# A change to a kernel

A Trainium2 kernel in raw Bass. Each change is traced through the code before it is run; then its result is given, and at the end why.

## The inputs

From the reference program:

~~~python
D_MODEL = 1024
BATCH = 1
SEQ = 128
DEPTH = 2
DEC_BATCH = 1
DEC_SEQ = 512
PAST_LEN = 128
GRID_W = 64
D_MIX = D_MODEL
D_ATTN = D_MIX // 2
D_CONV = D_MIX - D_ATTN
N_HEADS = 4
HEAD_DIM = D_ATTN // (2 * N_HEADS)
V_DIM = 2 * HEAD_DIM
CONV_W = 3
D_FF = 2816
ROPE_BASE = 10000.0
EPS = 1e-6
Q_BLOCK = 128
N_MOD = 6
D_IN = 3 * D_ATTN + 3 * D_CONV
SPLITS = (D_ATTN, 2 * D_ATTN, 3 * D_ATTN, 3 * D_ATTN + D_CONV, 3 * D_ATTN + 2 * D_CONV)
kernel_name = 'hybrid_diffattn_shortconv_dit_step'
_drawn_inputs = setup_inputs
def setup_inputs(seed: int = 0) -> dict:
    key = jax.random.key(seed)
    ks = jax.random.split(key, 24)
    f32 = jnp.float32
    nrm = lambda k, shape, s: jax.random.normal(k, shape, f32) * s
    return {
        'x_prompt': nrm(ks[0], (BATCH, SEQ, D_MODEL), 1.0),
        'x_sample': nrm(ks[1], (DEC_BATCH, DEC_SEQ, D_MODEL), 1.0),
        'cache_k': nrm(ks[2], (DEC_BATCH, DEPTH, PAST_LEN, N_HEADS, 2, HEAD_DIM), 1.0),
        'cache_v': nrm(ks[3], (DEC_BATCH, DEPTH, PAST_LEN, N_HEADS, V_DIM), 1.0),
        'c': nrm(ks[4], (DEC_BATCH, D_MODEL), 1.0),
        'c_ctx': nrm(ks[5], (D_MODEL,), 1.0),
        'w_mod': nrm(ks[6], (DEPTH, D_MODEL, N_MOD * D_MODEL), D_MODEL ** -0.5),
        'b_mod': nrm(ks[7], (DEPTH, N_MOD * D_MODEL), 0.02),
        'norm1_g': 1.0 + nrm(ks[8], (DEPTH, D_MODEL), 0.02),
        'w_in': nrm(ks[9], (DEPTH, D_MODEL, D_IN), D_MODEL ** -0.5),
        'q_norm_g': 1.0 + nrm(ks[10], (DEPTH, HEAD_DIM), 0.02),
        'k_norm_g': 1.0 + nrm(ks[11], (DEPTH, HEAD_DIM), 0.02),
        'lambda_q1': nrm(ks[12], (DEPTH, HEAD_DIM), 0.1),
        'lambda_k1': nrm(ks[13], (DEPTH, HEAD_DIM), 0.1),
        'lambda_q2': nrm(ks[14], (DEPTH, HEAD_DIM), 0.1),
        'lambda_k2': nrm(ks[15], (DEPTH, HEAD_DIM), 0.1),
        'subln_g': 1.0 + nrm(ks[16], (DEPTH, V_DIM), 0.02),
        'conv_w': nrm(ks[17], (DEPTH, CONV_W, D_CONV), CONV_W ** -0.5),
        'conv_norm_g': 1.0 + nrm(ks[18], (DEPTH, D_CONV), 0.02),
        'w_out': nrm(ks[19], (DEPTH, D_MIX, D_MODEL), D_MIX ** -0.5),
        'norm2_g': 1.0 + nrm(ks[20], (DEPTH, D_MODEL), 0.02),
        'w_up': nrm(ks[21], (DEPTH, D_MODEL, 2 * D_FF), D_MODEL ** -0.5),
        'ffn_conv_w': nrm(ks[22], (DEPTH, CONV_W, 2 * D_FF), CONV_W ** -0.5),
        'w_down': nrm(ks[23], (DEPTH, D_FF, D_MODEL), D_FF ** -0.5),
    }
def setup_inputs(seed=0):
    import zlib
    import numpy as np
    out = dict(_drawn_inputs(seed))
    spreads = {}
    factors = {'norm1_g': 2.932,
     'q_norm_g': 8.0,
     'lambda_q1': 3.171,
     'lambda_q2': 4.166,
     'lambda_k2': 5.615,
     'subln_g': 6.35,
     'conv_norm_g': 5.401,
     'norm2_g': 3.163}
    for name, (base, spread) in spreads.items():
        noise = np.random.default_rng([zlib.crc32(name.encode()), seed]).standard_normal(out[name].shape)
        drawn = base * np.exp(spread * noise) if base else spread * noise
        out[name] = __import__('jax').numpy.asarray(drawn.astype(out[name].dtype))
    for name, factor in factors.items():
        out[name] = (out[name] * factor).astype(out[name].dtype)
    return out
~~~

## The kernel

This version passes the check below. Parts that the changes do not touch are left out, as marked.

~~~python
import math
from contextlib import ExitStack
import concourse.bass as bass
import numpy as np
from concourse import mybir
F32 = mybir.dt.float32
F32R = mybir.dt.float32r
ALU = mybir.AluOpType
ACT = mybir.ActivationFunctionType
AX = mybir.AxisListType
ds = bass.ds
P = 128
D = 1024
KT = D // P
DEPTH = 2
SEQ, DEC, PAST = 128, 512, 128
NH, HD, VD = 4, 64, 128
D_ATTN = D_CONV = 512
FF = 2816
NMOD = 6
# ... lines 21 to 23 left out
T = 644
HALF = T // 2
C_PROMPT, C_SAMPLE = 1, 130
TOK_TILES = [C_PROMPT] + [C_SAMPLE + P * i for i in range(DEC // P)]
NT = len(TOK_TILES)
PIECES = [(C_PROMPT, SEQ, 0, C_PROMPT, 0), (C_SAMPLE, HALF - C_SAMPLE, 0, C_SAMPLE, 1),
# ... lines 30 to 32 left out
B_RMS = [(5, 6), (5, 6), (3, 4)]
B_SUM, C_SUM = 6, 400
N_KEY = PAST + DEC
TILE_SEQ = [0] + [1] * (DEC // P)
K_PROMPT, K_PAST, K_SAMPLE = 0, SEQ, SEQ + PAST
UC = 256
SLOT = KT * UC
QC, KH = 512, KT // 2
# ... lines 41 to 46 left out
CHUNKS = [6, 6, 5, 5]
CH0 = [0, 6, 12, 17]
S_LAYER = N_GATE - N_CLASSIC
FIRST = 1
HELD = CLASSIC[1]
BLK = KH * P
DW = 2 * P
MOD_PRE = 8
MOD_LAYER = 24
MOD_RING = MOD_LAYER - 8
RAW_SLOT = (N_SPLIT + MOD_RING) // 2
RAW_PRE = 0
MOD_PRE_G, MOD_LAYER_G = MOD_PRE // 2, MOD_LAYER // 2
NORM1, MIXN = 2 * KT, 2 * 4
NORMED = NORM1 + MIXN
# ... lines 62 to 67 stand in the diff
    split = [("split", n) for n in range(N_SPLIT)]
    order = split[0:4]
# ... lines 70 to 93 left out
def down_banks(c, m):
    last = bank_set(s_gates(c)[-1])
# ... lines 96 to 124 left out
OT_BANKS = [2, 3, 4, 0, 1]
MOD_BANK = 7
# ... lines 127 to 132 stand in the diff
                norm2_g, w_up, ffn_conv_w, w_down, ident_in, rope_in, y_prompt, y_sample, new_k, new_v):
    ctx = ExitStack()
    with ctx:
        def sb(name, shape, dt=F32, scope=None):
            return (scope or ctx).enter_context(nc.sbuf_tensor(name, shape, dt))
        def sem(name):
            return ctx.enter_context(nc.semaphore(name))
        x = sb("x", [P, KT, T])
        raw_all = sb("raw_all", [P, 9 * BLK])
# ... lines 142 to 144 left out
        w_hi = sb("w_hi", [P, 2, SLOT], F32R)
        w_lo = sb("w_lo", [P, 2, SLOT], F32R)
# ... lines 147 to 154 left out
        junk = sb("junk", [P, VD])
        rope = sb("rope", [P, 2, 4, HD])
        vecs = sb("vecs", [P, DEPTH, V_N])
        modv = sb("modv", [P, NMOD, KT, 2])
        gain = sb("gain", [P, KT, 2])
        cT = sb("cT", [P, KT, QUAD])
        mod_row = sb("mod_row", [P, 2 * UC])
        qkg = sb("qkg", [P, 2, DEPTH, HD])
        neglam = sb("neglam", [P, DEPTH])
        lam_s = sb("lam_s", [P, 4])
        eps = sb("eps", [P, 1])
# ... lines 166 to 179 left out
        h_hi = sb("h_hi", [P, KT, T], F32R, scope=mix)
        h_lo = sb("h_lo", [P, KT, T], F32R, scope=mix)
# ... lines 182 to 185 left out
        rope_q = sb("rope_q", [P, 2, 2, 4, HD], scope=mix)
# ... lines 187 to 193 left out
        hn = sb("hn", [P, 4, T], scope=norm)
# ... lines 195 to 229 left out
        hfull = sb("hfull", [P, KT, T], scope=plain)
# ... lines 231 to 233 left out
        ps = ctx.enter_context(nc.psum_tensor("ps", [P, 8, 512], F32))
# ... lines 235 to 238 left out
        raw = raw_all[:, 0:2 * SLOT].rearrange("p (b n) -> p b n", b=2)
# ... lines 240 to 246 left out
        raw_full = [sem("raw_full0"), sem("raw_full1")]
        pre_full = [sem("pre_full%d" % u) for u in range(MOD_PRE)]
        hi_done = [sem("hi_done0"), sem("hi_done1")]
        split_full = [sem("split_full0"), sem("split_full1")]
        unit_done = [sem("unit_done0"), sem("unit_done1")]
        mod_used = sem("mod_used")
        row_read, modT_full, mod_ready = sem("row_read"), sem("modT_full"), sem("mod_ready")
        c_in, small_in, rows_in, rope_full, xp_in, kv_in, out_done = (
            sem(s) for s in ("c_in", "small_in", "rows_in", "rope_full", "xp_in", "kv_in", "out_done"))
        part_in = [sem("part_in0"), sem("part_in1")]
        part_hi, part_lo = sem("part_hi"), sem("part_lo")
# ... lines 258 to 268 left out
        diag_ready, rb_full = sem("diag_ready"), sem("rb_full")
        tmp_ready, hh_ready, h_ready = sem("tmp_ready"), sem("hh_ready"), sem("h_ready")
# ... lines 271 to 280 left out
        out_full = sem("out_full")
        xr_ready, hh2_ready, h2_ready, tsum_ready, thi_ready, t_ready = (
# ... lines 283 to 289 stand in the diff
        up_lo = [sem("up_lo%d" % i) for i in range(4)]
# ... lines 291 to 315 left out
        def _(sp):
# ... lines 317 to 352 left out
            for l in range(DEPTH):
                def free_of_split(n):
                    sp.wait_ge(split_full[n % 2], usable(l, n))
                def free_of_mod(k):
                    sp.wait_ge(mod_used, l * MOD_LAYER + (MOD_PRE + k))
# ... lines 358 to 384 left out
                def gap_second():
                    sp.wait_ge(mix_ready, MIXN * (l + 1))
                    for i in range(2):
                        layer, unit = mod_source(2 * GAP_A[l] + 2 + i)
                        sp.dma_start(mod_x[:, i, :].rearrange("p (t n) -> p t n", n=UC),
                                     w_mod_v[:, layer * KT:(layer + 1) * KT, unit * UC:(unit + 1) * UC]
                                     ).then_inc(modx_full, 16)
# ... lines 392 to 397 stand in the diff
                        free_of_split(j) if before == "split" else free_of_mod(j + 1)
                    kind, n = ORDER[l][r]
                    if l == 0 and r == 3:
                        sp.wait_ge(mod_used, 6)
                        first_mods(0, (0, 1))
                    elif l == 0 and r == 4:
                        sp.wait_ge(mod_used, 8)
# ... lines 405 to 466 left out
                def down_block(c, q):
                    last = s_gates(c)[-1]
                    if q == 0:
                        sp.wait_ge(up_lo[1], su(l, last) + 1)
                        for b in (2, 4, 5):
                            sp.wait_ge(sum_full[b], summed(l, last))
                    elif q == 1:
                        sp.wait_ge(up_lo[3], su(l, last) + 1)
                    else:
                        sp.wait_ge(dn_lo[q % 2], dq(l, c, q - 2) + 1)
                    k0 = l * (FF // P) + CH0[c]
                    sp.dma_start(raw[:, q % 2, 0:CHUNKS[c] * DW].rearrange("p (t n) -> p t n", n=DW),
                                 w_down_v[:, k0:k0 + CHUNKS[c], q * DW:(q + 1) * DW]).then_inc(dn_full[q % 2], 16)
# ... lines 480 to 497 left out
        def _(pool):
# ... lines 499 to 506 left out
                pool.dma_start(vrow[0:3 * V_FT - P, l, 2, :], fr[P:3 * V_FT, :]).then_inc(rows_in, 16)
# ... lines 508 to 513 stand in the diff
                if l:
                    pool.wait_ge(stat_full, 3 * l + 1)
# ... lines 516 to 519 left out
                pool.wait_ge(mod_used, MOD_LAYER * l + MOD_PRE + 4)
# ... lines 521 to 525 left out
                def add_block(dst, src, which):
                    pool.dma_start(raw_f[:, BLK * dst:BLK * (dst + 1)], raw_f[:, BLK * src:BLK * (src + 1)],
                                   accum_op=ALU.add).then_inc(sum_full[which], 16)
# ... lines 529 to 532 left out
                    add_block(b, a22, 1)
                pool.wait_ge(hi_done[1], l * SPLIT_SLOT + (G_U + 1) // 2 + 1)
# ... lines 535 to 540 stand in the diff
                    pool.wait_ge(blk_full[2], loaded(l, g, 2))
                    add_block(2, s1_block(g), 2)
# ... lines 543 to 561 left out
        def _(pe):
            mm = nc.tensor.matmul
            def gemm(out, b, kt, width, col, mov_hi, mov_lo):
                wh = w_hi[:, b, 0:kt * width].rearrange("p (t n) -> p t n", n=width)
                wl = w_lo[:, b, 0:kt * width].rearrange("p (t n) -> p t n", n=width)
                for k in range(kt):
                    mm(out, wh[:, k, col:col + P], mov_hi(k), start=k == 0, stop=False)
                    mm(out, wh[:, k, col:col + P], mov_lo(k), start=False, stop=False)
                    ins = mm(out, wl[:, k, col:col + P], mov_hi(k), start=False, stop=k == kt - 1)
                return ins
            def mod_sum(l, h, u, b, landed_at):
                if b == "x" or b == "t":
                    pe.wait_ge(modx_full if b == "x" else modt_full, 32 * (l + 1))
                    wu = (mod_x if b == "x" else mod_t)[:, u, :].rearrange("p (t n) -> p t n", n=UC)
                    if b == "t" and u == 0:
                        pe.wait_ge(mod_ready, MOD_LAYER_G * l + h + MOD_PRE_G)
# ... lines 578 to 584 stand in the diff
                        pe.wait_ge(mod_ready, h)
                    pe.wait_ge(pre_full[h + 4 * u], 32)
                    wu = pre_unit(h + 4 * u).rearrange("p (t n) -> p t n", n=UC)
                else:
                    pe.wait_ge(raw_full[b], landed_at)
                    wu = raw[:, b, :].rearrange("p (t n) -> p t n", n=UC)
                    if u == 0:
                        pe.wait_ge(mod_ready, MOD_LAYER_G * l + h + MOD_PRE_G)
# ... lines 593 to 599 stand in the diff
                if l is None:
# ... lines 601 to 613 stand in the diff
                        c0 = C_SUM + NT * last + t
                        ins = mm(ps[:, B_SUM, c0:c0 + 1], part[:, TOK_TILES[t]:TOK_TILES[t] + P], ones[:, 0:1],
                                 start=True, stop=True)
                ins.then_inc(stat_full, 1)
            def spread(l, which, t0=0, t1=NT):
                for t, off, n, h, p0 in TILE_CUTS:
                    if not t0 <= t < t1:
                        continue
                    if off == 0:
                        pe.wait_ge(diag_ready, 3 * NT * l + (NT * which + t + 1))
                    ins = mm(ps[:, B_RMS[which][h], p0:p0 + n], ones[:, :], diag[:, t * P + off:t * P + off + n],
                             start=True, stop=True)
                    if off + n == P:
                        ins.then_inc(rb_full, 1)
# ... lines 628 to 670 left out
            mm(ps[:, 1, 0:256], ones[0:1, :], brow[0:1, 512:768], start=True, stop=True)
            mm(ps[:, 0, :], ones[0:1, :], brow[0:1, 0:512], start=True, stop=True).then_inc(setup_full, 1)
            pe.wait_ge(cT_ready, 1)
            for u in range(2):
                mod_sum(None, 0, u, None, None)
            pe.wait_ge(rows_copied, 1)
            spread(0, 0, 0, 3)
            mod_turn(None, 0)
# ... lines 679 to 686 stand in the diff
                    wl = w_lo[:, b, :].rearrange("p (t n) -> p t n", n=QC)
                    mm(ps[:, t, :], h_hi[:, k, col:col + P], wh[:, i, :], start=k == 0, stop=False)
                    mm(ps[:, t, :], h_hi[:, k, col:col + P], wl[:, i, :], start=False, stop=False)
                    return mm(ps[:, t, :], h_lo[:, k, col:col + P], wh[:, i, :], start=False, stop=k == KT - 1)
# ... lines 691 to 697 left out
                def normed(k, t):
                    pe.wait_ge(h_ready, NORM1 * l + 2 * k + (2 if t else 1))
# ... lines 700 to 706 left out
                def first_pair_sum(h):
                    for u in range(2):
                        mod_sum(l, h, u, "q", None)
                if l == 0:
                    pe.wait_ge(part_lo, 1)
                    for k in range(KT - 2):
                        if k == 2:
                            pe.wait_ge(split_full[0], usable(l, 0))
                        elif k == KH:
                            pe.wait_ge(split_full[1], usable(l, 1))
# ... lines 717 to 725 left out
                    for t0, t1 in ((0, 3), (3, NT)):
                        for k in range(KT - 2, KT):
                            for t in range(t0, t1):
# ... lines 729 to 732 left out
                                if k == KT - 2 and t == 1:
                                    first_pair_sum(0)
                        if t0 == 0:
                            mod_turn(l, 0)
                    first_pair_sum(1)
                else:
                    pe.wait_ge(split_full[0], usable(l, 0))
# ... lines 740 to 752 stand in the diff
                            normed(k, t)
                            ins = qkv_step(1, t, k - KH)
                            if k == KT - 1:
# ... lines 756 to 762 stand in the diff
                ins.then_inc(qkT_full, 1)
                for p in range(1, 3):
                    pe.wait_ge(split_full[0], l * SPLIT_SLOT + 2 + p)
# ... lines 766 to 778 left out
                    pe.wait_ge(split_full[1], l * SPLIT_SLOT + 2 + p)
# ... lines 780 to 782 left out
                def conv_half(i):
                    n = C_U + i // 4
                    b, tile, h = n % 2, (i % 4) // 2, i % 2
                    if i % 4 == 0:
                        pe.wait_ge(split_full[b], usable(l, n))
# ... lines 788 to 797 left out
                def qk_scores(i):
# ... lines 799 to 803 left out
                    for s in range(2):
                        if t == 0:
                            parts, k0 = [(0, SEQ)], K_PROMPT
                        else:
                            parts, k0 = ([(512, N_KEY), (0, 512)], [(384, N_KEY), (0, 384)])[s], K_PAST
# ... lines 809 to 947 left out
                def product(b, part, bank, first):
                    out = ps[:, bank, 0:HALF]
                    hh, hl, slot = (hc_hi, hc_lo, part) if part < T1 else (ht_hi, ht_lo, part - T1)
                    for k in range(KH):
                        c0 = BLK * b + P * k
# ... lines 953 to 1048 left out
        def _(act):
            A = nc.scalar.activation
            def rows(l, h):
                if l is None:
                    act.wait_ge(mod_used, 2 * h + 2)
                    if h:
# ... lines 1055 to 1061 stand in the diff
            act.wait_ge(const_ready, 2)
            small = []
# ... lines 1064 to 1074 left out
            A(crow[:, :], crow[:, :], ACT.Silu).then_inc(silu_c, 1)
# ... lines 1076 to 1086 left out
            def rms_of(l, which, scale):
                act.wait_ge(sum_ready, 3 * l + (1 + which))
                A(rms5[:, :], rms5[:, :], ACT.Sqrt, bias=eps[:, :], scale=scale).then_inc(rms_ready, 1)
            rms_of(0, 0, 1.0 / D)
            def split_hi_of(l, n, i=None, size=SLOT):
# ... lines 1092 to 1096 left out
                A(w_hi[:, b, 0:size], raw[:, b, 0:size], ACT.Copy).then_inc(hi_done[b], 1)
            def part_split_hi(s):
                act.wait_ge(part_in[s], 16)
                A(w_hi[:, 0, s * 2 * QC:(s + 1) * 2 * QC], raw[:, 0, s * 2 * QC:(s + 1) * 2 * QC], ACT.Copy
                  ).then_inc(hi_done[0] if s else part_hi, 1)
# ... lines 1102 to 1105 left out
            A(lamb[:, :, :, :].rearrange("p a l n -> p (a l n)"), ps[:, 0, :], ACT.Copy).then_inc(rows_copied, 1)
            rows(None, 0)
            part_split_hi(0)
            for l in range(DEPTH):
                def split_hi(n, i=None, size=SLOT):
                    split_hi_of(l, n, i, size)
                def rms(which, scale):
                    rms_of(l, which, scale)
                def norm_hi(k):
                    for s, (c0, n) in enumerate(((C_PROMPT, SEQ), (C_SAMPLE, DEC))):
                        act.wait_ge(tmp_ready, NORMED * l + 2 * k + s + 1)
                        A(h_hi[:, k, c0:c0 + n], hn[:, k % 4, c0:c0 + n], ACT.Identity,
# ... lines 1118 to 1123 stand in the diff
                        part_split_hi(1)
                        rows(None, 1)
                        act.wait_ge(lam_ready, 1)
                        A(lam_s[:, :], lam_s[:, :], ACT.Exp).then_inc(lam_exp, 1)
                        A(junk[:, 0:1], eps[:, :], ACT.Sqrt)
                    elif l == 0 and k == 3:
                        split_hi(1)
                        rows(None, 2)
                    elif l == 0 and k == 5:
# ... lines 1133 to 1140 stand in the diff
                def qk_copy(n):
                    bank = 5 if n == 0 else 6 - (n - 1) % NT % 2
                    if n == 0:
                        dst = kT[:, :, K_PAST:K_PAST + P]
                    elif n <= NT:
                        dst = qT[:, :, (n - 1) * P:n * P]
                    else:
                        t = n - 1 - NT
                        c0 = K_PROMPT if t == 0 else K_SAMPLE + (t - 1) * P
                        dst = kT[:, :, c0:c0 + P]
                    act.wait_ge(qkT_full, 11 * l + (n + 1))
                    A(dst, ps[:, bank, :].rearrange("p (s n) -> p s n", n=P), ACT.Copy).then_inc(qkT_read, 1)
                def item(p, t):
# ... lines 1154 to 1161 left out
                    A(qraw[:, n % 2, :], ps[:, t, :], ACT.Copy).then_inc(qkv_read, 1)
# ... lines 1163 to 1167 left out
                for p in range(3):
                    for t in range(NT):
                        if t == NT - 1 and p:
                            rows(l, 2 * p)
                        if p:
                            qk_copy(1 + (p - 1) * NT + t)
                    if p:
                        split_hi(2 * p + 2)
# ... lines 1176 to 1182 stand in the diff
                        if t == NT - 1:
                            split_hi(2 * p + 3)
# ... lines 1185 to 1191 left out
                        A(v[:, t + (t > 0), :], ps[:, t, :], ACT.Copy).then_inc(v_ready, 1)
                for i in range(HALVES):
                    unit, tile, h = i // 4, (i % 4) // 2, i % 2
                    if unit % 3 == 0:
# ... lines 1196 to 1201 left out
                        A(cgb[:, tile, h * HALF:(h + 1) * HALF], ps[:, h, 0:HALF], ACT.Copy).then_inc(cg_read, 1)
                    if 1 <= i < ROUNDS + 1:
                        w = P if (i - 1) % NT == 0 else N_KEY
                        act.wait_ge(aT_full, ROUNDS * l + i)
                        A(aT[:, 0:w], probsT[:, 0:w], ACT.Copy).then_inc(aT_ready, 1)
# ... lines 1207 to 1219 left out
                    if 2 <= i < ROUNDS + 2:
# ... lines 1221 to 1225 left out
                        if r == ROUNDS - 1:
                            act.drain()
                            A(ssq_o[:, :], ssq_o[:, :], ACT.Sqrt, bias=eps[:, :], scale=1.0 / VD
                              ).then_inc(orms_ready, 1)
                for t in range(NT):
                    c0 = TOK_TILES[t]
# ... lines 1232 to 1237 left out
                for h in range(2):
                    for k in range(4):
                        act.wait_ge(tmp_ready, NORMED * l + (NORM1 + 4 * h + k + 1))
# ... lines 1241 to 1243 left out
                        ins.then_inc(hh_ready, 1)
# ... lines 1245 to 1249 left out
                for n in range(4):
                    square(2 * n)
                    if l < LAST:
                        rows(l, 6 + n)
                    square(2 * n + 1)
                    if n < 3:
# ... lines 1256 to 1269 stand in the diff
                    h_full(k)
                    h_high(k)
                    if k == 4:
                        act.wait_ge(modT_full, MOD_LAYER_G * l + (MOD_PRE_G + GAP_A[l] + 1))
                        rows(l, GAP_A[l] + 1)
                def combo_hi(part, kh, h, order):
                    act.wait_ge(tsum_ready, 4 * l + order)
                    A(t_part(part, 0), hfv[:, KH * kh:KH * (kh + 1), h, :], ACT.Copy).then_inc(thi_ready, 1)
# ... lines 1278 to 1295 left out
                def centre(g, s):
# ... lines 1297 to 1305 left out
                    A(cen[:, s, :], u[:, s, :], ACT.Copy, scale=vecs[:, l, w:w + 1]).then_inc(cen_ready, 1)
                def silu(g):
                    act.wait_ge(taps_ready, 2 * (N_GATE * l + g) + 1)
                    A(cen[:, 0, :], cen[:, 0, :], ACT.Silu).then_inc(silu_ready, 1)
# ... lines 1310 to 1365 left out
                for c in range(len(CHUNKS)):
# ... lines 1367 to 1396 left out
                    last = CH0[c] + CHUNKS[c] - 1
# ... lines 1398 to 1429 left out
        def _(dve):
# ... lines 1431 to 1441 left out
            def mod_post(l, h):
                dve.wait_ge(modT_full, MOD_LAYER_G * l + (MOD_PRE_G + h + 1))
                vec = (h // 2 + 2) % NMOD
                c0 = vec * KT + 4 * (h % 2)
# ... lines 1446 to 1475 left out
            for k in range(KT):
# ... lines 1477 to 1484 left out
                elif k == KT - 2:
                    dve.wait_ge(halves_ready, 1)
                    V.tensor_tensor(rms5[:, :], rms5[:, :], rms5b[:, :], ALU.add).then_inc(sum_ready, 1)
            dve.wait_ge(setup_full, 2)
            V.tensor_copy(vecs[:, 0, :], ps[:, 5, 0:V_N])
            def reciprocals_of(l, which):
                if l or which:
                    dve.wait_ge(stat_full, 3 * l + (1 + which))
                    V.tensor_reduce(rms5[:, :], ps[:, B_SUM, C_SUM:C_SUM + 2 * NT].rearrange(
                        "p (a t) -> p t a", a=2), axis=AX.X, op=ALU.add).then_inc(sum_ready, 1)
                dve.wait_ge(rms_ready, 3 * l + (1 + which))
                V.reciprocal(rms5[:, :], rms5[:, :])
                dve.drain()
# ... lines 1498 to 1501 left out
            def split_lo_of(l, n, i=None, size=SLOT):
                b = n % 2
                dve.wait_ge(hi_done[b], at(l * SPLIT_SLOT + (n // 2 + 1), i))
                V.tensor_tensor(w_lo[:, b, 0:size], raw[:, b, 0:size], w_hi[:, b, 0:size].bitcast(F32),
                                ALU.subtract).then_inc(split_full[b], 1)
# ... lines 1507 to 1513 left out
            dve.drain()
# ... lines 1515 to 1517 left out
            for l in range(DEPTH):
                def split_lo(n, i=None, size=SLOT):
                    split_lo_of(l, n, i, size)
                def gains(vec, gain_col, k0=0, k1=KT):
                    V.scalar_tensor_tensor(out=gain[:, k0:k1, :], in0=modv[:, vec + 1, k0:k1, :], scalar=1.0,
                                           in1=vecs[:, l, gain_col + k0:gain_col + k1].unsqueeze(2).broadcast_to(
# ... lines 1524 to 1534 stand in the diff
                        if i < k1:
                            if i >= 4:
                                dve.wait_ge(h_ready, NORM1 * l + 2 * (i - 3))
                            for c0, n, h, p0, s in PIECES:
                                ins = V.scalar_tensor_tensor(
                                    out=hn[:, i % 4, c0:c0 + n], in0=x[:, i, c0:c0 + n], scalar=gain[:, i, s:s + 1],
# ... lines 1541 to 1548 stand in the diff
                                dve.wait_ge(hh_ready, NORMED * l + 2 * k + s + 1)
                                V.scalar_tensor_tensor(
                                    out=h_lo[:, k, c0:c0 + n], in0=hn[:, k % 4, c0:c0 + n],
# ... lines 1552 to 1557 stand in the diff
                            V.memset(buf[:, :, a:e].bitcast(F32), 0.0)
                    dve.drain()
                if l:
                    clear_pads()
                    gains(0, V_N1)
                    dve.drain()
                    reciprocals(0)
# ... lines 1565 to 1570 stand in the diff
                        if k:
                            first_post(k // 2)
# ... lines 1573 to 1581 stand in the diff
                    dve.wait_ge(lam_exp, 1)
                    V.tensor_tensor(neglam[:, :], lam_s[:, DEPTH:2 * DEPTH], lam_s[:, 0:DEPTH], ALU.subtract)
# ... lines 1584 to 1604 stand in the diff
                    dve.wait_ge(qsq_ready, 2 * NT * l + (n + 1))
                    V.tensor_reduce(st8[:, n % 2, :], groups(sq[:, 0:D_ATTN]), axis=AX.X, op=ALU.add
                                    ).then_inc(qsum_ready, 1)
                for p in range(3):
                    if p:
                        split_lo(2 * p + 2)
# ... lines 1611 to 1618 stand in the diff
                        if t == NT - 1 and p:
# ... lines 1620 to 1626 left out
                        dve.drain()
                        V.tensor_tensor(groups(q), groups(q),
                                        st8[:, n % 2, :].unsqueeze(2).broadcast_to([P, 8, HD]), ALU.mult)
                        dve.drain()
# ... lines 1631 to 1639 left out
                        for m in range(2):
                            def member(ap, m):
                                return ap.rearrange("p (a m n) -> p a m n", m=2, n=16)[:, :, m, :]
# ... lines 1643 to 1645 left out
                        dve.drain()
                        V.tensor_tensor(qn[:, t, :], rt[:, 0, :], rt[:, 1, :], ALU.add).then_inc(qk_ready, 1)
# ... lines 1648 to 1719 left out
                for t in range(NT):
                    c0 = TOK_TILES[t]
# ... lines 1722 to 1849 left out
                def c11(g):
                    n = su(l, g)
                    dve.wait_ge(prod_done, 7 * n + 4)
                    dve.wait_ge(s1_ready, n + 1)
                    V.tensor_tensor(ub[:, 0, 0:HALF], ps[:, BANKS[bank_set(g)][2], 0:HALF], s1[:, :], ALU.add
                                    ).then_inc(c11_ready, 1)
                def c22(g):
                    n = su(l, g)
                    dve.wait_ge(prod_done, 7 * n + 5)
                    dve.wait_ge(p5_ready, n + 1)
                    V.scalar_tensor_tensor(out=ub[:, 1, HALF:T], in0=ps[:, BANKS[bank_set(g)][0], 0:HALF],
                                           scalar=-1.0, in1=p5[:, :], op0=ALU.mult, op1=ALU.subtract
                                           ).then_inc(c22_ready, 1)
# ... lines 1863 to 1871 left out
                V.tensor_tensor(h11, h11, h12, ALU.subtract).then_inc(tsum_ready, 1)
                V.tensor_tensor(h12, h22, h12, ALU.subtract).then_inc(tsum_ready, 1)
                dve.drain()
# ... lines 1875 to 1886 left out
                for c in range(len(CHUNKS)):
                    for g in s_gates(c):
# ... lines 1889 to 1895 left out
                        elif prev is not None:
                            first_taps(prev)
                            last_taps(prev)
                        if g == FIRST:
                            combo_lo(T4, h21, 4)
# ... lines 1901 to 1912 stand in the diff
                            up_split_lo(nxt, 2)
# ... lines 1914 to 1916 left out
                    last = CH0[c] + CHUNKS[c] - 1
                    first_taps(last)
                    last_taps(last)
# ... lines 1920 to 1988 left out
~~~

## The check

Each version is built for the chip and then run in the instruction-level simulator with its race detector on. The run must end, and the outputs must be finite and agree with the reference within bounds. A version can fail by a data race, a semaphore race, a deadlock, NaN or inf, wrong values, a read of memory that it has not written, or a refusal by the build. The simulator fills memory that was never written with NaN and refuses most reads of bytes that still belong to an earlier tile.

## Change 1, to the kernel above

~~~diff
--- before.py
+++ after.py
@@ -62,6 +62,7 @@
 LAG = 3
 QUAD = 32
 LAST = DEPTH - 1
+POOL_FULL = 2
 GAP_A = [10] * LAST + [6]
 def load_order(l):
     mod = [("mod", j) for j in range(MOD_LAYER)]
@@ -127,6 +128,8 @@
 PRE_SLOT = {0: 0, 4: 2, 1: 1, 5: 3, 2: 4, 6: 5, 3: 6, 7: 7}
 def mod_bank(l, h):
     return 2 if l is not None and h == GAP_A[l] + 1 else MOD_BANK
+def sum_bank(l, h):
+    return 4 if l and h == 1 else mod_bank(l, h)
 LAM_INIT = [0.8 - 0.6 * math.exp(-0.3 * i) for i in range(DEPTH)]
 def hybrid_step(nc, x_prompt, x_sample, cache_k, cache_v, c_sample, c_ctx, w_mod, b_mod, norm1_g, w_in, q_norm_g,
                 k_norm_g, lambda_q1, lambda_k1, lambda_q2, lambda_k2, subln_g, conv_w, conv_norm_g, w_out,
@@ -283,7 +286,7 @@
             sem(s) for s in ("xr_ready", "hh2_ready", "h2_ready", "tsum_ready", "thi_ready", "t_ready"))
         modq_full, v_in = [sem("modq_full%d" % u) for u in range(4)], sem("v_in")
         modx_full, modt_full = sem("modx_full"), sem("modt_full")
-        hf_ready, tap0_ready = sem("hf_ready"), sem("tap0_ready")
+        hf_ready, hp_ready, tap0_ready = sem("hf_ready"), sem("hp_ready"), sem("tap0_ready")
         blk_full = [sem("blk_full%d" % b) for b in range(9)]
         sum_full = {b: sem("sum_full%d" % b) for b in (1, 2, 4, 5)}
         up_hi = [sem("up_hi%d" % i) for i in range(4)]
@@ -392,6 +395,8 @@
                 if l:
                     sp.wait_ge(dn_lo[1], dq(l - 1, len(CHUNKS) - 1, 3) + 1)
                     split_unit(1)
+                else:
+                    sp.wait_ge(part_lo, 1)
                 for r in range(2, len(ORDER[l])):
                     before, j = ORDER[l][r - 2]
                     if l or r not in (3, 4):
@@ -508,6 +513,9 @@
             for i, src in enumerate((lambda_q1, lambda_k1, lambda_q2, lambda_k2, q_norm_g, k_norm_g)):
                 pool.dma_start(brow[0:1, i * P:(i + 1) * P], src.rearrange("(a l) n -> a (l n)", a=1)
                                ).then_inc(rows_in, 16)
+            pool.wait_ge(part_hi, 1)
+            nc.gpsimd.tensor_tensor(w_lo[:, 0, 0:2 * QC], raw[:, 0, 0:2 * QC], w_hi[:, 0, 0:2 * QC].bitcast(F32),
+                                    ALU.subtract).then_inc(part_lo, 1)
             pool.wait_ge(hh_ready, 4)
             pool.dma_start(rope[:, :, :, :], rope_in).then_inc(rope_full, 16)
             for l in range(DEPTH):
@@ -535,6 +543,11 @@
                 pool.wait_ge(diag_ready, 3 * NT * (l + 1))
                 nc.gpsimd.tensor_tensor(w_lo[:, 1, :], raw[:, 1, :], w_hi[:, 1, :].bitcast(F32), ALU.subtract
                                         ).then_inc(split_full[1], 1)
+                for k in range(POOL_FULL, KT):
+                    pool.wait_ge(xr_ready, KT * l + k + 1)
+                    part = hfull[:, k, C_PROMPT:C_PROMPT + SEQ]
+                    nc.gpsimd.tensor_scalar(part, part, gain[:, k, 0:1], modv[:, 3, k, 0:1], ALU.mult, ALU.add
+                                            ).then_inc(hp_ready, 1)
                 first_sum(FIRST)
                 for g in S_GATES:
                     pool.wait_ge(sum_full[1], summed(l, g))
@@ -578,7 +591,7 @@
                 elif b == "q":
                     pe.wait_ge(modq_full[2 * h + u], 16 * (l + 1))
                     wu = mod_q[:, 2 * h + u, :].rearrange("p (t n) -> p t n", n=UC)
-                    if u == 0:
+                    if u == 0 and not (l and h):
                         pe.wait_ge(mod_ready, MOD_LAYER_G * l + h + MOD_PRE_G)
                 elif l is None:
                     if h and u == 0:
@@ -593,7 +606,7 @@
                 for part in range(2):
                     for q in range(4):
                         k = 4 * part + q
-                        ins = mm(ps[QUAD * q:QUAD * (q + 1), mod_bank(l, h), u * UC:(u + 1) * UC], cT[:, k, :],
+                        ins = mm(ps[QUAD * q:QUAD * (q + 1), sum_bank(l, h), u * UC:(u + 1) * UC], cT[:, k, :],
                                  wu[:, k, :], start=part == 0, stop=part == 1)
                 ins.then_inc(mod_used, 1)
             def mod_turn(l, h):
@@ -601,13 +614,17 @@
                     pe.wait_ge(row_read, h + 1)
                 else:
                     pe.wait_ge(row_read, MOD_LAYER_G * l + h + (MOD_PRE_G + 1))
+                if l and h == 1:
+                    pe.wait_ge(mod_ready, MOD_LAYER_G * l + MOD_PRE_G + 1)
                 for t in range(4):
                     ins = nc.tensor.transpose(ps[:, mod_bank(l, h), t * P:(t + 1) * P],
                                               mod_row[:, t * P:(t + 1) * P], ident[:, :])
                 ins.then_inc(modT_full, 1)
-            def stat(l, which):
+            def stat(l, which, between=None):
                 pe.wait_ge(ssq_ready, 3 * l + (1 + which))
                 for last, part in enumerate((ssq, sq)):
+                    if last and between:
+                        between()
                     if last and which != 1:
                         pe.wait_ge(sq_ready, 16 * l + KT * (1 + which // 2))
                     for t in range(NT):
@@ -679,8 +696,12 @@
             spread(0, 0, 3, NT)
             for l in range(DEPTH):
                 if l:
-                    stat(l, 0)
+                    stat(l, 0, lambda: mod_sum(l, 0, 0, "q", None))
+                    mod_sum(l, 0, 1, "q", None)
                     spread(l, 0)
+                    mod_turn(l, 0)
+                    for u in range(2):
+                        mod_sum(l, 1, u, "q", None)
                 def qkv_step(b, t, i):
                     col, k = TOK_TILES[t], b * KH + i
                     wh = w_hi[:, b, :].rearrange("p (t n) -> p t n", n=QC)
@@ -740,13 +761,11 @@
                     for k in range(KH):
                         for t in range(NT):
                             normed(k, t)
+                            if k == 0 and t == NT - 1:
+                                pe.wait_ge(row_read, MOD_LAYER_G * l + (MOD_PRE_G + 2))
                             ins = qkv_step(0, t, k)
                         if k == KH - 1:
                             ins.then_inc(unit_done[0], 1)
-                        if k == 1:
-                            first_pair_sum(0)
-                        elif k == 3:
-                            mod_turn(l, 0)
                     pe.wait_ge(split_full[1], usable(l, 1))
                     for k in range(KH, KT):
                         for t in range(3):
@@ -756,7 +775,6 @@
                                 ins.then_inc(qkv_full, 1)
                     qkv_unit(1, 3)
                     qkv_unit(1, 4)
-                    first_pair_sum(1)
                 pe.wait_ge(kv_in, 16 * l + 16)
                 for s in range(4):
                     ins = nc.tensor.transpose(ps[:, 5, s * P:(s + 1) * P], kc[:, s * P:(s + 1) * P], ident[:, :])
@@ -1055,7 +1073,9 @@
                         act.wait_ge(modT_full, h)
                 else:
                     act.wait_ge(mod_used, MOD_LAYER * l + (MOD_PRE + 2 * h + 2))
-                A(mod_row[:, :], ps[:, mod_bank(l, h), :], ACT.Copy).then_inc(row_read, 1)
+                    if l and h == 1:
+                        act.wait_ge(modT_full, MOD_LAYER_G * l + (MOD_PRE_G + 1))
+                A(mod_row[:, :], ps[:, sum_bank(l, h), :], ACT.Copy).then_inc(row_read, 1)
             act.wait_ge(const_ready, 1)
             act.dma_start(crow[0:KT, :], c_ctx.rearrange("(t n) -> t n", n=P)).then_inc(c_in, 16)
             act.dma_start(crow[KT:2 * KT, :], c_sample.rearrange("b (t n) -> (b t) n", n=P)).then_inc(c_in, 16)
@@ -1118,6 +1138,7 @@
                           bias=modv[:, 0, k, s:s + 1]).then_inc(hh_ready, 1)
                 if l:
                     rms(0, 1.0 / D)
+                    rows(l, 0)
                 for k in range(KT):
                     norm_hi(k)
                     if l == 0 and k == 1:
@@ -1133,8 +1154,8 @@
                         rows(None, 3)
                     elif l and k == 3:
                         split_hi(1)
-                    elif l and k == 5:
-                        rows(l, 0)
+                    elif l and k == 1:
+                        rows(l, 1)
                 if l == 0:
                     rows(l, 0)
                 split_hi(2)
@@ -1176,7 +1197,7 @@
                     for t in range(2 if p == 0 else 0, NT):
                         if t == NT - 1 and p:
                             rows(l, 2 * p + 1)
-                        if t == 3 and p == 0:
+                        if t == 2 and p == 0 and l == 0:
                             rows(l, 1)
                         if t == NT - 1 and p == 0:
                             qk_copy(0)
@@ -1256,14 +1277,17 @@
                         split_hi(O_U + n + 2)
                 split_hi(G_U + 1)
                 rms(2, 1.0 / D)
+                A(junk[:, 1:2], eps[:, :], ACT.Silu)
                 def h_full(k):
                     act.wait_ge(xr_ready, KT * l + k + 1)
-                    for c0, n, s in ((C_PROMPT, SEQ, 0), (C_SAMPLE, DEC, 1)):
+                    for c0, n, s in ((C_PROMPT, SEQ, 0), (C_SAMPLE, DEC, 1))[0 if k < POOL_FULL else 1:]:
                         ins = A(hfull[:, k, c0:c0 + n], hfull[:, k, c0:c0 + n], ACT.Identity,
                                 bias=modv[:, 3, k, s:s + 1], scale=gain[:, k, s:s + 1])
                     ins.then_inc(hf_ready, 1)
                 def h_high(k):
                     act.wait_ge(hf_ready, KT * l + k + 1)
+                    if k >= POOL_FULL:
+                        act.wait_ge(hp_ready, (KT - POOL_FULL) * l + (k - POOL_FULL + 1))
                     base = k // KH * T
                     A(hb_hi[:, k % KH, base:base + T], hfull[:, k, :], ACT.Copy).then_inc(hh2_ready, 1)
                 for k in range(KT):
@@ -1524,11 +1548,36 @@
                                                [P, k1 - k0, 2]), op0=ALU.add, op1=ALU.mult)
                 def reciprocals(which):
                     reciprocals_of(l, which)
-                def part_split_lo(s):
-                    dve.wait_ge(hi_done[0] if s else part_hi, 1)
-                    part = slice(s * 2 * QC, (s + 1) * 2 * QC)
+                def second_part_lo():
+                    dve.wait_ge(hi_done[0], 1)
+                    part = slice(2 * QC, 4 * QC)
                     V.tensor_tensor(w_lo[:, 0, part], raw[:, 0, part], w_hi[:, 0, part].bitcast(F32), ALU.subtract
-                                    ).then_inc(split_full[0] if s else part_lo, 1)
+                                    ).then_inc(split_full[0], 1)
+                def norm_pair(k0):
+                    def scaled(i, pieces):
+                        for c0, n, h, p0, s in pieces:
+                            ins = V.scalar_tensor_tensor(
+                                out=hn[:, i % 4, c0:c0 + n], in0=x[:, i, c0:c0 + n], scalar=gain[:, i, s:s + 1],
+                                in1=ps[:, B_RMS[0][h], p0:p0 + n], op0=ALU.mult, op1=ALU.mult)
+                        ins.then_inc(tmp_ready, 1)
+                    def low(k, s):
+                        c0, n = ((C_PROMPT, SEQ), (C_SAMPLE, DEC))[s]
+                        dve.wait_ge(hh_ready, 2 * k + s + 1)
+                        V.scalar_tensor_tensor(
+                            out=h_lo[:, k, c0:c0 + n], in0=hn[:, k % 4, c0:c0 + n], scalar=modv[:, 0, k, s:s + 1],
+                            in1=h_hi[:, k, c0:c0 + n].bitcast(F32), op0=ALU.add, op1=ALU.subtract
+                            ).then_inc(h_ready, 1)
+                    if k0 == 0:
+                        dve.wait_ge(rb_full, NT)
+                    scaled(k0, PIECES[0:1])
+                    scaled(k0, PIECES[1:])
+                    low(k0, 0)
+                    scaled(k0 + 1, PIECES[0:1])
+                    low(k0, 1)
+                    scaled(k0 + 1, PIECES[1:])
+                    low(k0 + 1, 0)
+                    low(k0 + 1, 1)
+                    dve.drain()
                 def norm_tiles(k0, k1):
                     dve.wait_ge(rb_full, 3 * NT * l + NT)
                     for i in range(k0, k1 + 1):
@@ -1541,8 +1590,6 @@
                                     in1=ps[:, B_RMS[0][h], p0:p0 + n], op0=ALU.mult, op1=ALU.mult)
                                 if c0 != C_SAMPLE:
                                     ins.then_inc(tmp_ready, 1)
-                        if i == 0 and l == 0:
-                            part_split_lo(0)
                         if i >= k0 + 1:
                             k = i - 1
                             for s, (c0, n) in enumerate(((C_PROMPT, SEQ), (C_SAMPLE, DEC))):
@@ -1552,6 +1599,19 @@
                                     scalar=modv[:, 0, k, s:s + 1], in1=h_hi[:, k, c0:c0 + n].bitcast(F32),
                                     op0=ALU.add, op1=ALU.subtract).then_inc(h_ready, 1)
                     dve.drain()
+                def rope_tables():
+                    dve.wait_ge(mod_used, MOD_LAYER * l + MOD_PRE + 1)
+                    dve.wait_ge(rope_full, 16)
+                    for a in range(2):
+                        g4 = qkg[:, a, l, :].unsqueeze(1).broadcast_to([P, 4, HD])
+                        V.tensor_tensor(rope_q[:, a, 0, :, :], rope[:, 0, :, :], g4, ALU.mult)
+                        for m in range(2):
+                            def member(ap, m):
+                                return ap.rearrange("p (a m n) -> p a m n", m=2, n=16)[:, :, m, :]
+                            V.tensor_tensor(member(rope_q[:, a, 1, :, :].rearrange("p t n -> p (t n)"), m),
+                                            member(rope[:, 1, :, :].rearrange("p t n -> p (t n)"), m),
+                                            g4.rearrange("p t (a m n) -> p t a m n", m=2, n=16)[:, :, :, 1 - m, :],
+                                            ALU.mult)
                 def clear_pads():
                     for buf in (h_hi, h_lo):
                         for a, e in ((0, 1), (C_SAMPLE - 1, C_SAMPLE), (T - 2, T)):
@@ -1565,6 +1625,7 @@
                     norm_tiles(0, 4)
                     split_lo(1)
                     norm_tiles(4, KT)
+                    rope_tables()
                     mod_post(l, 0)
                 else:
                     for k in range(0, KT, 2):
@@ -1573,9 +1634,9 @@
                         dve.drain()
                         gains(0, V_N1, k, k + 2)
                         dve.drain()
-                        norm_tiles(k, k + 2)
+                        norm_pair(k)
                         if k == 0:
-                            part_split_lo(1)
+                            second_part_lo()
                             clear_pads()
                         elif k == 2:
                             split_lo(1)
@@ -1584,21 +1645,9 @@
                     dve.drain()
                     for j in range(DEPTH):
                         V.tensor_scalar(neglam[:, j:j + 1], neglam[:, j:j + 1], -LAM_INIT[j], None, ALU.add)
+                    rope_tables()
                     mod_post(l, 0)
                 split_lo(2)
-                def rope_tables():
-                    dve.wait_ge(mod_used, MOD_LAYER * l + MOD_PRE + 1)
-                    dve.wait_ge(rope_full, 16)
-                    for a in range(2):
-                        g4 = qkg[:, a, l, :].unsqueeze(1).broadcast_to([P, 4, HD])
-                        V.tensor_tensor(rope_q[:, a, 0, :, :], rope[:, 0, :, :], g4, ALU.mult)
-                        for m in range(2):
-                            def member(ap, m):
-                                return ap.rearrange("p (a m n) -> p a m n", m=2, n=16)[:, :, m, :]
-                            V.tensor_tensor(member(rope_q[:, a, 1, :, :].rearrange("p t n -> p (t n)"), m),
-                                            member(rope[:, 1, :, :].rearrange("p t n -> p (t n)"), m),
-                                            g4.rearrange("p t (a m n) -> p t a m n", m=2, n=16)[:, :, :, 1 - m, :],
-                                            ALU.mult)
                 def groups(ap):
                     return ap.rearrange("p (g n) -> p g n", n=HD)
                 def group_sums(n):
@@ -1611,8 +1660,6 @@
                         mod_post(l, 2 * p)
                     for t in range(NT if p < 2 else 0):
                         n = NT * p + t
-                        if t == 1 and p == 0:
-                            rope_tables()
                         if t == 3 and p == 0:
                             mod_post(l, 1)
                             split_lo(3)
@@ -1901,12 +1948,17 @@
                         up_split_lo(g, 3)
                         if prev is not None and prev != HELD:
                             gate_mult(prev)
+                        if g == FIRST:
+                            c11(g)
+                            c22(g)
                         if nxt is not None:
                             up_split_lo(nxt, 0)
-                        c11(g)
+                        if g != FIRST:
+                            c11(g)
                         if prev is not None:
                             gate_lo(prev)
-                        c22(g)
+                        if g != FIRST:
+                            c22(g)
                         if nxt is not None:
                             up_split_lo(nxt, 1)
                             c12(g)
~~~

### Trace

1. The hunks, in diff order.
   - POOL_FULL=2; `sum_bank` is bank 4 for l=1, h=1 and otherwise `mod_bank`.
   - New semaphore `hp_ready`.
   - SP in layer 0 waits `part_lo` >= 1 before its r loop.
   - Pool computes `w_lo[:, 0, 0:1024]` and increments `part_lo`; it also computes prompt columns of `hfull` for k=2..7.
   - PE: `mod_sum` for (1,1) drops its `mod_ready` wait and targets bank 4; `mod_turn(1,1)` gains a wait; `stat` takes `between`; layer 1's first two mod pairs move before qkv; bank 4's first qkv write waits `row_read`.
   - ACT: `rows(1,0)` and `rows(1,1)` move earlier, `rows(0,1)` moves one turn earlier, a Silu writes `junk`, and `h_full` covers only the sample for k>=2.
   - DVE: `norm_pair` is new, `part_split_lo(0)` is gone, `rope_tables` is earlier, and c11/c22 are reordered for FIRST.

2. Layer-0 split on Pool. ACT's `part_split_hi(0)` waits `part_in[0]`, writes `w_hi` and increments `part_hi`. Pool waits `part_hi` >= 1, then reads the same 2*QC=1024 columns of raw and `w_hi`. All three operands are SBUF fp32 or F32R, so PSUM is not involved. PE waits `part_lo` >= 1 before its first k. Could SP overwrite raw under Pool's read? `split_full[0]` no longer implies that Pool finished, but the new `else: sp.wait_ge(part_lo, 1)` stands ahead of r=2. ACT's later rewrite of `w_hi` slot 0 is in a left-out body. Its `unit_done` gate would follow PE's use, and PE has waited `part_lo`.

3. Does SP's new wait close a cycle? `part_hi` needs `rows(None, 0)`, so `mod_used` 2. That comes from PE's pre units, whose loads are issued earlier than r=3's `mod_used` 6 step. Pool's earlier work is small DMAs, and its `hh_ready` 4 wait comes after the subtraction. No cycle shows.

4. `norm_pair(0)`. `scaled(0, PIECES[0:1])` gives `tmp_ready` 1 and `PIECES[1:]` gives 2. `low(0,0)` waits `hh_ready` 1; ACT for s=0 waited `tmp_ready` 1. Then `tmp_ready` 3, `low(0,1)` on `hh_ready` 2, `tmp_ready` 4, and the lows of tile 1 on 3 and 4. `h_ready` rises 1..4 in k order, as `normed` expects (2k+1, 2k+2). In the last pair (6,7) the totals are `tmp_ready` 16 and `h_ready` 16, which equals NORM1.
   Is `hn[:, i % 4]` reused safely at i=4 without the old `h_ready` wait? Tile 0's ACT reads ended before `hh_ready` 2, which DVE waited on. DVE's own reads were followed by `dve.drain()` at the end of the pair. The reuse is ordered.

5. `second_part_lo` waits `hi_done[0]` >= 1. ACT issues that after `norm_hi(1)`, which needs `tmp_ready` 4, already posted by the pair. DVE reaches it without waiting on its own later work. `gain` for k, k+1 is drained before each pair.

6. Layer 1, mod pair 0. `mod_sum(1,0,0)` waits `modq_full[0]` >= 32 and `mod_ready` >= 12+0+4=16. Sixteen is the layer-0 total (4+12), so every earlier transpose was evacuated. It writes bank 7 between the two halves of `stat`, which write bank 6 at C_SUM. Could bank 7 still hold a layer-0 down result being read, since `between()` precedes the `sq_ready` wait? `down_banks` is left out past its first line, so this is open. B_SUM is written at the same point already, but that says nothing about bank 7.

7. Is the `modq_full` wait now a cycle? Pool waits `stat_full` >= 4 in layer 1, and `stat_full` now comes after `modq_full`. A `mod_q` load in Pool's left-out lines after that wait would hang. SP has `first_mods(0, (0, 1))` gated on `mod_used` 6, with a further gate at 8, which points to SP issuing these loads. The layer-1 call is not printed. Nothing printed makes the cycle.

8. Layer-1 handshake. Sums (1,0,0) and (1,0,1) bring `mod_used` to 34. ACT does `rms(0)`, then `rows(1,0)` waits 24+8+2=34, reads bank 7 and makes `row_read` 17. PE's `spread` needs `diag_ready`, which needs `rms_ready`; `rms` is issued before `rows`, so nothing is circular. `mod_turn(1,0)` waits `row_read` 17, transposes into bank 7 and makes `modT_full` 17. Sums (1,1) go to bank 4 and bring `mod_used` to 36.
   Is bank 4 free? PE has by then passed `diag_ready` for the new layer, which rests on squares of all finished x tiles. Layer-0 down results were therefore read.

9. `rows(1,1)` follows `norm_hi(1)`. It waits `mod_used` 36 and `modT_full` 17, so `mod_row` has been read by the transposes. It reads bank 4 and makes `row_read` 18. PE at k=0, t=4 waits 12+4+2=18 before its bank-4 write. Can ACT reach that point? It needs `tmp_ready` for tiles 0 and 1, which DVE gives using only `rb_full` and `hh_ready`. This closes. Each quadrant's start flag for u=1 clears bits only after u=0's group has completed.

10. `mod_turn(1,1)` overwrites bank 7 and waits `mod_ready` 17, so `mod_post(1,0)` has read it. That post waits only `modT_full` 17 after `rope_tables`. The latter waits `mod_used` 33, met in `stat`, and the persistent `rope_full`. Later `mod_sum(1,2)` keeps the `mod_ready` 18 wait.

11. Layer 0, `rope_tables` before `mod_post(0,0)`. It waits `mod_used` 9, given by PE at k=6, t=1. PE's needs there include `h_ready`, `part_lo`, the splits, `modq_full` and `mod_ready` 4; DVE finished its norms first. PE's `first_pair_sum(1)` waits `mod_ready` 5, which follows. `rows(0,1)` at t=2 waits `mod_used` 12, and PE's route there needs `row_read` 5 from `rows(0,0)`, issued earlier. `rope_q` keeps its guards. The neighbours of `rope_q` in memory are unprinted.

12. Pool's `hfull` work. For k=2, l=0 it waits `xr_ready` 3, and for k=7 it waits 8. It writes columns 1..128 while ACT writes 130..641, so the two are disjoint. `h_high` waits `hp_ready` (k-1), up to 6, and in layer 1 7..12, matching six increments per layer. The arithmetic mult by `gain`, then add `modv[:,3]`, matches scale and bias. Both scalars are fp32 [P,1]. ACT relied on `xr_ready` alone for them, and Pool has the same wait. DVE readers behind `hh2_ready` inherit the `hp_ready` order. `combo_lo`'s own wait is left out.
    Does placing this before `first_sum` starve anything? `xr_ready` comes from normalisation, and products need h2 first, so this only delays.

13. Reordered c11/c22 for g=1. c22 needs `prod_done` 7n+5 and `p5_ready`. Products of g use g's splits, all issued by DVE by `up_split_lo(g, 3)`. Does ACT need the next gate's low split before p5? No printed wait of ACT does; its loop is left out. The increments keep one per gate.

14. The Silu on `junk[:, 1:2]` reads `eps`, long written, and its result is unused. The existing Sqrt warm-up has the same form.

15. No printed line yields a fault. The riskiest access is the bank-4 sum of pair (1,1), closed by `pe.wait_ge(row_read, MOD_LAYER_G * l + (MOD_PRE_G + 2))`. The residual risks are the unprinted `mod_q` load in layer 1 (hang) and bank 7 against the last down block (race). The forecast is a pass.

Verdict before the run: it passes the check (chance of passing: 72 in 100).

### Result

The version passed the check. It also gave the right result on a Trainium2 chip.

## Why change 1 passed

A near version failed with a data race:

~~~text
RaceCondition: Single-core race (core 0)
WRITE(raw_all) without proper synchronization with prior op READ(raw_all) which is Pool instruction #16, but this WRITE is only synchronized with Pool instructions through #4. The current op is SDMA packets on HWDGE queue of SP (qSPDynamicHW) engines 0,1,2,3,4,5,6,7,8,9,10,11,12,13,14,15 (#24 on engine 0).
Prior Instruction I-949 :  PL TensorTensor wait:S[part_hi]>=1 out=[dt.float32r@w_lo_set:[[4096, 128], [1, 1024]]] in=[dt.float32@raw_all_set:[[4608, 128], [1, 1024]], dt.float32@w_hi_set:[[4096, 128], [1, 1024]]] op=AluOpType.subtract  update:S[part_lo]++1
[cut]
~~~

From that version to this one:

~~~diff
--- before.py
+++ after.py
@@ -396,4 +396,6 @@
                     sp.wait_ge(dn_lo[1], dq(l - 1, len(CHUNKS) - 1, 3) + 1)
                     split_unit(1)
+                else:
+                    sp.wait_ge(part_lo, 1)
                 for r in range(2, len(ORDER[l])):
                     before, j = ORDER[l][r - 2]
~~~

In layer 0 the low half of the first 1024 columns of `raw` is now computed by Pool, which reads `raw` after `part_hi` and raises `part_lo`. SP later refills that space. For r=2 it waits on `free_of_split(j)`, that is on `split_full[0]`, which DVE raises in `second_part_lo` for the other 1024 columns.

Before the change both parts were DVE instructions in one in-order queue, with a drain between them, so `split_full[0]` covered both reads. Now it says nothing about Pool. The new `else: sp.wait_ge(part_lo, 1)`, ahead of the r loop, restores the order.

The near version lacks only that branch. Its message names the reader exactly: Pool #16 (I-949), a subtract over 1024 elements of `raw_all`, waiting on `part_hi` and raising `part_lo`. The write on `qSPDynamicHW` was synchronized with Pool only through #4. The message does not print the writing DMA's instruction; it is likely the r=2 load.

The deciding rule comes from the message: a write must be ordered after the earlier read. The code shows that only `part_lo` carries that order to SP. The passing version is correct in the simulator and was also right on a chip.

The trace in hindsight. The forecast was right. Step 2 decided it: it asked whether SP could overwrite `raw` under Pool's read, saw that `split_full[0]` no longer vouches for Pool, and closed on the new `part_lo` wait. Recounted, the 1024 columns, the layer-1 values 34, 36, 17 and 18, and the `hp_ready` totals 6 and 12 hold. Steps 6 and 7 rested on left-out lines, and step 7 also guessed who issues the `mod_q` loads; steps 2, 12 and 13 leaned in part on unprinted bodies. The pass settles, for the simulator, both open doubts: no race on bank 7 against the down block and no hang through `modq_full`. The correct chip run reports neither fault, but one run does not prove their absence there.

To carry over. When one part of a split moves from an engine to another, check every wait that frees the source buffer: a semaphore raised by the old engine for the remaining part no longer covers the moved read by itself, so the refilling DMA's queue needs a wait on the new engine's completion, or on an engine that has waited for it before raising its semaphore.
